# A change to a kernel

A Trainium2 kernel in raw Bass. Each change is traced through the code before it is run; then its result is given, and at the end why.

## The inputs

From the reference program:

~~~python
D_MODEL = 1024
BATCH = 1
SEQ = 512
DEPTH = 2
DEC_BATCH = 8
DEC_SEQ = 8
PAST_LEN = 4096
PAGE_SIZE = 128
R_HEADS = 6
R_DK = 64
R_DV = 64
G_HEADS = 6
G_DK = 32
G_DV = 64
G_RANK = 16
G_NORMALIZER = 16.0
M_HEADS = 4
M_DK = 64
M_DV = 64
CONV_W = 4
R_W = R_HEADS * R_DV
G_W = G_HEADS * G_DV
M_W = M_HEADS * M_DV
D_MIX = R_W + G_W + M_W
X_HEADS = 4
X_HD = D_MODEL // X_HEADS
N_MEM = 256
D_FF = int(math.ceil(8 * D_MODEL / 3 / 256)) * 256
CHUNK = 128
EPS = 1e-6
ROPE_BASE = 10000.0
IN_SIZES = (R_HEADS * R_DK, R_HEADS * R_DK, R_W, R_W,
            G_HEADS * G_DK, G_HEADS * G_DK, G_W, G_W, G_RANK,
            2 * M_HEADS * M_DK, M_W, M_W, M_HEADS, M_HEADS)
D_IN = sum(IN_SIZES)
SPLIT_POINTS = tuple(int(v) for v in np.cumsum(IN_SIZES)[:-1])
kernel_name = 'hybrid_ret_gla_mlstm_step'
~~~

The reference program's inputs, by name, type and shape:

~~~text
x_prompt: float32 [1, 512, 1024]
x_sample: float32 [8, 8, 1024]
state_ret: float32 [2, 8, 6, 64, 64]
state_gla: float32 [2, 8, 6, 32, 64]
state_mlstm_C: float32 [2, 8, 4, 64, 64]
state_mlstm_n: float32 [2, 8, 4, 64]
state_mlstm_m: float32 [2, 8, 4]
state_mlstm_conv: float32 [2, 8, 3, 512]
cache_mem_k: float32 [2, 8, 256, 4, 256]
cache_mem_v: float32 [2, 8, 256, 4, 256]
mem_prompt: float32 [1, 256, 1024]
g_mix: float32 [2, 1024]
w_in: float32 [2, 1024, 3736]
w_ga2: float32 [2, 16, 192]
b_ga: float32 [2, 192]
conv_w: float32 [2, 4, 512]
conv_b: float32 [2, 512]
b_i: float32 [2, 4]
b_f: float32 [2, 4]
g_ret: float32 [2, 384]
g_gla: float32 [2, 384]
g_mlstm: float32 [2, 256]
w_out: float32 [2, 1024, 1024]
g_xattn: float32 [2, 1024]
g_mem: float32 [2, 1024]
w_xq: float32 [2, 1024, 1024]
w_xk: float32 [2, 1024, 1024]
w_xv: float32 [2, 1024, 1024]
w_xo: float32 [2, 1024, 1024]
g_ffn: float32 [2, 1024]
w_gate: float32 [2, 1024, 2816]
w_up: float32 [2, 1024, 2816]
w_down: float32 [2, 2816, 1024]
g_final: float32 [1024]
~~~

## The kernel

This version passes the check below. Parts that the changes do not touch are left out, as marked.

~~~python
import math
from contextlib import ExitStack
import numpy as np
import concourse.bass as bass
from concourse import mybir
from concourse.alu_op_type import AluOpType as ALU
D = 1024
SEQ, DEC_B, DEC_S, PAST = 512, 8, 8, 4096
NS = DEC_B * DEC_S
NT = SEQ + NS
HALF = NT // 2
DEPTH = 2
KB = D // 128
# ... lines 14 to 17 left out
CH = 128
NC = SEQ // CH
PAIRS = 8
Z_PAIRS = (3, 0, 2)
EPS = 1e-6
GROUPS = ((0, 3), (3, 3), (6, 2))
VW = 768 + 4 * 65
STEPS = [(c, g) for c in range(NC + 1) for g in range(3)]
# ... lines 26 to 32 left out
SCORE_BANK, KEY_BANK, LAST_BANK = (0, 6), (4, 5), (2, 3)
# ... lines 34 to 49 left out
COL = {"kd": 0, "kds": 6, "half": 12, "batch": 14, "cd": 22, "cds": 25, "final": 28, "bd4": 36}
NCOL = 40
# ... lines 52 to 54 left out
PER = {
    "split_done": 122,
    "unit_done": 122,     "kv_used": 8, "const_loaded": 64, "masks_loaded": 96, "kdg_ready": 2, "mem_loaded": 16, "vecs_loaded": 16, "xt_loaded": 16, "mem_used": 16,
# ... lines 58 to 60 left out
    "m_stored": 16, "kmem_loaded": 32, "y_stored": 16,
    "wh_ready": 122, "sq_ready": 24, "sq_used": 24, "stat_done": 3, "rs_var": 3, "rs_sqrt": 3,
    "rs_ready": 3, "rtok_done": 1, "rtok_ready": 1, "xh_ready": 24, "xl_ready": 24, "gemm_evac": 106,
    "v_evac": 10, "v_ones": 1, "rope_done": 6, "conv_sum": 4, "conv_out": 4, "conv_saved": 2,
# ... lines 65 to 71 stand in the diff
    "oh_ready": 8, "ol_ready": 8, "as_done": 4, "nmx_ready": 4, "p_exp": 4, "pn_ready": 4, "pt_done": 4,
# ... lines 73 to 79 stand in the diff
    return (CH * c, CH) if c < NC else (SEQ, NS)
class Signal:
    def __init__(self, nc, ctx, name, base=0):
        self.sem = ctx.enter_context(nc.semaphore(name))
        self.name, self.base, self.per, self.count = name, base, PER.get(name, 0), 0
    def tick(self, n=1):
        self.count += n
        return n
    def at(self, layer, k=None):
        return self.base + (self.count if k is None else layer * self.per + k)
def build(nc, t, o):
    ctx = ExitStack()
    with ctx:
        def sig(name, base=0):
            return Signal(nc, ctx, name, base)
# ... lines 95 to 99 left out
        def place(name, shape, at, dt=f32):
            return nc.alloc_sbuf_tensor_at(name, shape, dt, offset=at)
# ... lines 102 to 104 left out
        r_x = region(4 * KB * NT)
# ... lines 106 to 109 left out
        r_xh, r_xl = region(4 * KB * NT), region(4 * KB * NT)
        XH, XL = place("XH", [128, KB, NT], r_xh, f32r), place("XL", [128, KB, NT], r_xl, f32r)
# ... lines 112 to 122 left out
        r_q, r_k, r_g, r_v = region(18432), region(18432), region(18432), region(4 * 5 * VW)
        QT, KT = place("QT", [128, PAIRS, NT], r_q), place("KT", [128, PAIRS, NT], r_k)
        GT, V = place("GT", [128, PAIRS, NT], r_g), place("V", [128, NC + 1, VW], r_v)
# ... lines 126 to 137 left out
        IDENT, ONES = sb("IDENT", [128, 128]), sb("ONES", [128, 128])
# ... lines 139 to 143 left out
        VECS, COLS = sb("VECS", [128, 64]), sb("COLS", [128, NCOL])
# ... lines 145 to 147 left out
        ST = sb("ST", [128, PAIRS, 130])
        r_mix = region(12288)
        SMX = place("SMX", [128, 2, 768], r_mix)
        KTT = place("KTT", [128, 2, 384], r_mix + 6144)
# ... lines 152 to 155 left out
        SW = place("SW", [128, 2, NT], r_mix + 6912)
        r_e = region(9216)
        COS, SIN = place("COS", [128, NT], r_e), place("SIN", [128, NT], r_e + 2304)
# ... lines 159 to 167 stand in the diff
            [r_g + 4096 * i for i in range(4)] + [r_v + 4096 * i for i in range(5)] + [r_mix + 8192]
            + [r_xh + 4096 * i for i in range(4)])]
        FT = place("FT", [128, 4, NT], r_e)
# ... lines 171 to 174 left out
        KG = place("KG", [128, 3, 4, 128], r_kk)
        QB = place("QB", [128, 2, 3, 288], r_kk)
# ... lines 177 to 187 left out
        PS = ctx.enter_context(nc.psum_tensor("PS", [128, 8 * 512], f32))
        def bank(b, lo=0, n=512):
            return PS[:, 512 * b + lo:512 * b + lo + n]
        def heads_of(grp, c):
            return (2 * GROUPS[grp][1], CH) if c < NC else (GROUPS[grp][1], 2 * NS)
        def halves(pair):
            return PS[:, 1024 * pair:1024 * pair + 1024].rearrange("p (h x) -> p h x", h=2)[:, :, 0:HALF]
        def two(ap):
            return ap.rearrange("p (h x) -> p h x", h=2)
        def exponents(par, c):
            if c < NC:
                return bank(SCORE_BANK[par] + 1).rearrange("p (h i) -> p h i", h=4)
            return bank(7, 0, 256)[0:NS].rearrange("p (h i) -> p h i", h=4)
        def output_bank(s):
            return SCORE_BANK[s % 2] + 1 if STEPS[s][0] < NC else LAST_BANK[s % 2]
        def back_place(s):
            if s < 3 * NC - 2:
                return SCORE_BANK[(s + 2) % 2], 0
# ... lines 206 to 211 stand in the diff
            if STEPS[s][0] < NC:
                return KEY_BANK[s % 2]
            return (0, 1, 4)[p] if STEPS[s][1] < 2 else (6, 5, 4)[p]
# ... lines 215 to 217 left out
        def spread(ap, shape, *axes):
            for a in axes:
                ap = ap.unsqueeze(a)
            return ap.broadcast_to(shape)
# ... lines 222 to 232 left out
        mem_used = sig("mem_used")
# ... lines 234 to 293 left out
        gdexp_ready = sig("gdexp_ready")
        gk_diff = sig("gk_diff")
        gk_exp = sig("gk_exp")
# ... lines 297 to 303 stand in the diff
        wi_done = sig("wi_done")
        wi_used = sig("wi_used")
        enm_done = sig("enm_done")
# ... lines 307 to 310 left out
        ma_done = sig("ma_done")
# ... lines 312 to 315 left out
        mb_done = sig("mb_done")
# ... lines 317 to 323 left out
        st_done = sig("st_done")
# ... lines 325 to 352 left out
        swap_done = [sig(f"swap_done{i}") for i in range(2)]
        dve_step = sig("dve_step")
        act_step = sig("act_step")
# ... lines 356 to 362 stand in the diff
                sp.dma_start(XT[:, 2 * i:2 * i + 2, :], t["x"][:, 2 * i:2 * i + 2, :]).then_inc(x_loaded[i].sem, 16)
            sp.dma_start(VECS[:, 0:NVEC], t["vecs"][0]).then_inc(vecs_loaded.sem, 16)
            for l in range(DEPTH):
# ... lines 366 to 380 left out
                def own_values_out(b):
                    r = slice(DEC_S * b, DEC_S * b + DEC_S)
                    sp.dma_start(diag.ap()[r, 0:12, b, :],
                                 V[r, NC, 0:768].rearrange("t (h v) -> t h v", h=12)).then_inc(diag_stored.sem, 16)
                    sp.dma_start(diag.ap()[r, 12:16, b, :],
                                 V[r, NC, 768:VW].rearrange("t (h v) -> t h v", h=4)[:, :, 0:64]).then_inc(diag_stored.sem, 16)
                def own_values_in(pair):
                    loaded = vb_loaded[1 if 3 <= pair < 6 else 0]
                    sp.dma_start(VB[pair][:, :, :, :], diag.ap()[:, 2 * pair:2 * pair + 2, :, :]).then_inc(loaded.sem, 16)
# ... lines 390 to 461 left out
                for n in range(6, MEM_UNITS):
                    sp.wait_ge(mem_used.sem, mem_used.at(l, n - 3))
# ... lines 464 to 470 left out
                sp.wait_ge(mb_done.sem, mb_done.at(l, 9))
                sp.wait_ge(diag_stored.sem, diag_stored.at(l, 256))
                sp.dma_start(SCG[:, :, :, :], t["sc"][l, :, 3:6]).then_inc(scg_loaded.sem, 16)
# ... lines 474 to 485 stand in the diff
                sp.dma_start(o["mem_v"][l], VOUT[:, :, :]).then_inc(vout_stored.sem, 16)
# ... lines 487 to 492 stand in the diff
                                      prompt_state(0, 6, 64, half)).then_inc(st_stored.sem, 16)
                    sp.dma_start(o["p_st"][l, 64 * half:64 * half + 64, 6:8, 0:65],
                                      prompt_state(6, 2, 65, half)).then_inc(st_stored.sem, 16)
                sp.wait_ge(mb_done.sem, mb_done.at(l, 13))
                own_values_in(6)
                own_values_in(7)
                sp.wait_ge(st_done.sem, st_done.at(l, 13))
                sp.dma_start(o["s_st"][l, :, 0:3], SC[:, :, :, :]).then_inc(sc_stored.sem, 16)
                sp.wait_ge(mb_done.sem, mb_done.at(l, 14))
                sp.dma_start(XT[:, :, :], t["x"] if l == 0 else o["y"]).then_inc(xt_loaded.sem, 16)
                units("out", "w_out", 3, 5)
                sp.wait_ge(st_done.sem, st_done.at(l, 14))
                sp.dma_start(o["s_st"][l, :, 3:6], SCG[:, :, :, :]).then_inc(sc_stored.sem, 16)
                sp.wait_ge(st_done.sem, st_done.at(l, 15))
# ... lines 507 to 515 left out
                sp.wait_ge(gated.sem, gated.at(l, len(STEPS)))
# ... lines 517 to 547 left out
        def _(pe):
            def mm(out, lhsT, rhs, start, stop):
                return nc.tensor.matmul(out, lhsT=lhsT, rhs=rhs, start=start, stop=stop)
# ... lines 551 to 556 left out
            for l in range(DEPTH):
# ... lines 558 to 640 left out
                for pp in range(2):
# ... lines 642 to 645 left out
                    last.then_inc(wi_done.sem, 1)
                pe.wait_ge(enm_ready.sem, enm_ready.at(l, 1))
# ... lines 648 to 652 left out
                last.then_inc(enm_done.sem, 1)
# ... lines 654 to 658 left out
                def memory_keys(b):
# ... lines 660 to 665 left out
                    last.then_inc(mem_used.sem, 1)
                def memory_values(n):
# ... lines 668 to 677 left out
                    last.then_inc(mem_used.sem, 1)
# ... lines 679 to 682 left out
                pe.wait_ge(wi_used.sem, wi_used.at(l, 2))
# ... lines 684 to 687 left out
                def scores(s):
                    c, grp = STEPS[s]
                    p0, n = GROUPS[grp]
                    t0, L = chunk_of(c)
                    q = SCORE_BANK[s % 2]
                    if s >= 2:
# ... lines 694 to 701 stand in the diff
                        pe.wait_ge(pre_done.sem, pre_done.at(l, 2 * c + 2 if c < NC else 2 * c + 1))
                        if c == NC:
# ... lines 704 to 716 stand in the diff
                                k = KGS[r, p, :] if grp == 1 else KT[r, p0 + p, t0:t0 + L]
                                b, at = own_scores(grp, e)
                                mm(bank(b, at + 64 * p, L)[0:L], k, QT[r, p0 + p, t0:t0 + L], True, True)
                def keys(s):
                    c, grp = STEPS[s]
                    p0, n = GROUPS[grp]
                    t0, L = chunk_of(c)
                    if grp == 1:
                        pe.wait_ge(kdg_ready.sem, kdg_ready.at(l, 1 if c == 0 else 2))
                    if 2 <= s < 3 * NC + 2:
                        pe.wait_ge(st_done.sem, st_done.at(l, s - 1))
                    kb, at = key_place(s)
                    for p in range(n):
                        src = KDG[:, p, t0:t0 + L] if grp == 1 else KT[:, p0 + p, t0:t0 + L]
                        last = nc.tensor.transpose(bank(kb, at + 128 * p, 128)[0:L], src, IDENT[:, :])
                    last.then_inc(ma_done.sem, 1)
                def outputs(s):
                    c, grp = STEPS[s]
                    p0, n = GROUPS[grp]
                    t0, L = chunk_of(c)
# ... lines 737 to 742 stand in the diff
                        for e in range(2):
                            vcol = 128 * (p0 + p) + 64 * e if grp < 2 else 768 + 130 * p + 65 * e
# ... lines 745 to 753 stand in the diff
                    p0, n = GROUPS[grp]
                    ob, par = output_bank(s), s % 2
                    W = 65 if grp == 2 else 64
# ... lines 757 to 764 left out
                    sm = SMX[0:NS, par, 0:256 * n].rearrange("p (q e i) -> p q e i", q=n, e=2)
                    for p in range(n):
# ... lines 767 to 772 left out
                        for e in range(2):
                            vcol = 128 * (p0 + p) + 64 * e if grp < 2 else 768 + 130 * p + 65 * e
# ... lines 775 to 778 left out
                    if grp >= 1:
                        pe.wait_ge(st_done.sem, st_done.at(l, 3 * NC + grp))
# ... lines 781 to 787 left out
                    last.then_inc(mb_done.sem, 1)
                def back(s):
# ... lines 790 to 796 left out
                    elif s == 3 * NC:
                        pe.wait_ge(sm_ready.sem, sm_ready.at(l, len(STEPS)))
# ... lines 799 to 972 left out
        def _(pool):
            nc.gpsimd.memset(ZERO[:, :], 0.0).then_inc(diag_zero.sem, 1)
            for l in range(DEPTH):
# ... lines 976 to 984 left out
                for s, (c, grp) in enumerate(STEPS):
# ... lines 986 to 988 left out
                    par = 6 * (s % 2)
# ... lines 990 to 1002 left out
        def _(act):
            def do(out, in_, func, **kw):
                return nc.scalar.activation(out, in_, func, **kw)
# ... lines 1006 to 1008 left out
            for l in range(DEPTH):
# ... lines 1010 to 1089 left out
                do(R1[:, :], FM[:, :], ACT.Abs).then_inc(act_step.sem, act_step.tick())
                upper("v", 7)
                act.wait_ge(act_step.sem, act_step.at(l))
                do(R1[:, :], R1[:, :], ACT.Exp, scale=-1.0).then_inc(act_step.sem, act_step.tick())
                act.wait_ge(act_step.sem, act_step.at(l))
                do(R1[:, :], R1[:, :], ACT.Ln, bias=1.0).then_inc(f_exp.sem, 1)
                act.wait_ge(w_diff.sem, w_diff.at(l, 1))
                do(R2[:, :], R2[:, :], ACT.Exp).then_inc(w_ready.sem, 1)
                act.wait_ge(mout_ready.sem, mout_ready.at(l, 1))
                do(IM[:, :], IM[:, :], ACT.Exp).then_inc(enm_ready.sem, 1)
                evacuate_v(1)
                def memory_key_copy(b):
                    stored = kout_stored[b % 2]
                    act.wait_ge(mem_used.sem, mem_used.at(l, b + 1))
                    act.wait_ge(stored.sem, stored.at(l, 16 * (b // 2)))
                    do(KOUT[:, b % 2, :], bank(LAST_BANK[b % 2], 0, NMEM), ACT.Copy).then_inc(mk_out.sem, 1)
                def memory_value_copy(ch):
                    act.wait_ge(mem_used.sem, mem_used.at(l, 12 + 4 * ch))
# ... lines 1108 to 1118 left out
                do(GA[:, :, :], GA[:, :, :], ACT.Exp, scale=-1.0).then_inc(act_step.sem, act_step.tick())
                act.wait_ge(act_step.sem, act_step.at(l))
# ... lines 1121 to 1123 left out
                do(small("gcd", 36), small("gend", 36), ACT.Exp, scale=1.0 / 16).then_inc(act_step.sem, act_step.tick())
                do(KGS[:, :, :], GB[:, :, SEQ:NT], ACT.Exp, scale=-1.0 / 16).then_inc(act_step.sem, act_step.tick())
                do(GA[:, :, :], GB[:, :, :], ACT.Exp, scale=1.0 / 16).then_inc(gexp_ready.sem, 1)
                memory_key_copy(1)
                act.wait_ge(gdiff_ready.sem, gdiff_ready.at(l, 1))
# ... lines 1129 to 1152 stand in the diff
                        do(XH[:, p, :], GT[:, p, :], ACT.Copy).then_inc(oh_ready.sem, 1)
                decay_keys(1)
# ... lines 1155 to 1167 stand in the diff
                        act.wait_ge(dm_ready.sem, dm_ready.at(l, c + 1))
                        d = SMX[0:L, i % 2, 0:512].rearrange("p (q i) -> p q i", q=4)[:, :, 0:L]
                        do(d, d, ACT.Exp).then_inc(dexp_ready.sem, 1)
                    if i == len(STEPS):
                        outputs_upper(0, 3)
                    if i >= 1:
                        s = i - 1
                        n, L = heads_of(STEPS[s][1], STEPS[s][0])
                        w = 64 * n
# ... lines 1177 to 1182 stand in the diff
                outputs_upper(6, 8)
                act.wait_ge(sc_stored.sem, sc_stored.at(l, 48))
                next_norm(1, "xattn", "out")
                root(1)
                def sample_exp(h):
                    act.wait_ge(xmx_ready.sem, xmx_ready.at(l, h + 1))
                    for st in range(2):
                        last = do(SS[:, h, st, :], bank(4 + h, NMEM * st, NMEM), ACT.Exp, scale=1.0 / 16,
                                  bias=small("mxs", 1, 2 * h + st), accum_out=small("sums", 1, 2 * h + st))
                    last.then_inc(xexp_ready.sem, 1)
                def prompt_exp(tc):
# ... lines 1194 to 1196 left out
                    for h in range(4):
                        at = 4 * (tc % 2) + h
                        last = do(PX[:, tc % 2, h, :], bank(2 * (tc % 2) + h // 2, 256 * (h % 2), 256), ACT.Exp,
                                  scale=1.0 / 16, bias=small("mx", 1, at), accum_out=small("sum", 1, at))
# ... lines 1201 to 1207 left out
                def prompt_upper(b):
                    act.wait_ge(pv_done.sem, pv_done.at(l, b + 1))
                    do(XH[:, b, 0:SEQ], bank(b % 4), ACT.Copy).then_inc(ah_ready.sem, 1)
# ... lines 1211 to 1275 left out
        def _(dve):
# ... lines 1277 to 1284 left out
            for l in range(DEPTH):
# ... lines 1286 to 1383 left out
                for b in range(IN_BLOCKS):
# ... lines 1385 to 1397 left out
                    elif b < 18:
# ... lines 1399 to 1402 left out
                        ps = bank(2 * r + 1, SEQ - HALF, NS).rearrange("p (b t) -> p b t", b=DEC_B)
                        last = tt(US[:, j, :, 3:11], ps, rs, ALU.mult)
                    else:
                        dst, scale = (QT, 32 ** -0.5) if b % 2 == 0 else (KT, 1.0)
# ... lines 1407 to 1449 left out
                ts(KT[:, 6:8, :], KT[:, 6:8, :], 0.125, None, ALU.mult).then_inc(conv_scaled.sem, 1)
# ... lines 1451 to 1457 left out
                dve.wait_ge(gate_ready.sem, gate_ready.at(l, PAIRS))
                ts(FM[:, :], FM[:, :], BIF[:, 1:2], None, ALU.add).then_inc(dve_step.sem, dve_step.tick())
                dve.wait_ge(dve_step.sem, dve_step.at(l))
                ts(IM[:, :], IM[:, :], BIF[:, 0:1], None, ALU.add).then_inc(f_ready.sem, 1)
# ... lines 1462 to 1464 left out
                V_.tensor_tensor_scan(R2[:, :], MRESET[:, :], FM[:, :], 0.0, ALU.mult, ALU.add).then_inc(dve_step.sem, dve_step.tick())
# ... lines 1466 to 1474 left out
                V_.tensor_tensor_scan(R1[:, :], MNEG[:, :], IM[:, :], 0.0, ALU.add, ALU.max).then_inc(dve_step.sem, dve_step.tick())
# ... lines 1476 to 1483 left out
                ts(R2[:, 0:CH], R1[:, 0:CH], -1.0, None, ALU.mult).then_inc(dve_step.sem, dve_step.tick())
                for c in range(1, NC):
                    ts(R2[:, CH * c:CH * c + CH], R1[:, CH * c:CH * c + CH], -1.0, R1[:, CH * c - 1:CH * c],
                            ALU.mult, ALU.add).then_inc(dve_step.sem, dve_step.tick())
                tt(R2[:, SEQ:NT].rearrange("p (b t) -> p b t", b=DEC_B),
                                    spread(M0[:, :], [4, DEC_B, DEC_S], 2),
# ... lines 1490 to 1495 stand in the diff
                dve.wait_ge(dve_step.sem, dve_step.at(l))
                V_.memset(ROWS[32:36, :], 1.0).then_inc(dve_step.sem, dve_step.tick())
                V_.tensor_copy(ROWS[0:4, :], FM[:, :]).then_inc(dve_step.sem, dve_step.tick())
                ts(ROWS[64:68, :], R1[:, :], -1.0, None, ALU.mult).then_inc(dve_step.sem, dve_step.tick())
                V_.tensor_copy(RHS[0:4, :, :], spread(COLS[0:4, COL["bd4"]:COL["bd4"] + 4], [4, 4, 128], 2)).then_inc(dve_step.sem, dve_step.tick())
                dve.wait_ge(masks_loaded.sem, 6 * 16)
                for p in range(3):
                    tt(QI[:, p, 0:SEQ].rearrange("p (c i) -> p c i", c=NC),
                            QT[:, p, 0:SEQ].rearrange("p (c i) -> p c i", c=NC),
                            spread(QD[:, p, :], [128, NC, CH], 1), ALU.mult).then_inc(dve_step.sem, dve_step.tick())
                    last = tt(QI[:, p, SEQ:NT].rearrange("p (b i) -> p b i", b=DEC_B),
                              QT[:, p, SEQ:NT].rearrange("p (b i) -> p b i", b=DEC_B),
# ... lines 1508 to 1511 left out
                for pp in range(2):
                    dve.wait_ge(wi_done.sem, wi_done.at(l, pp + 1))
                    b0 = (6, 0)[pp]
                    wi = PS[:, 512 * b0:512 * b0 + 1024].rearrange("p (h x) -> p h x", h=2)
                    tt(two(QI[:, 6 + pp, :]), wi[:, :, 0:HALF], two(QT[:, 6 + pp, :]), ALU.mult).then_inc(dve_step.sem, dve_step.tick())
# ... lines 1517 to 1521 left out
                    V_.tensor_copy(
                        small("mscale", 8, 12 * pp + NC),
                        wi[:, 1, at:at + NS].rearrange("p (b t) -> p b t", b=DEC_B)[:, :, 7]).then_inc(wi_used.sem, 1)
                dve.wait_ge(enm_done.sem, enm_done.at(l, 1))
# ... lines 1526 to 1531 left out
                for p in range(3):
                    V_.tensor_tensor_scan(GB[:, p, :], GRESET[:, :], ZB[:, p, :], 0.0, ALU.mult, ALU.add).then_inc(dve_step.sem, dve_step.tick())
# ... lines 1534 to 1539 left out
                V_.tensor_copy(gend[:, :, 0:NC], chunks[:, :, :, CH - 1]).then_inc(dve_step.sem, dve_step.tick())
# ... lines 1541 to 1576 left out
                def before_end(s):
# ... lines 1578 to 1580 left out
                    t0, L = chunk_of(c)
# ... lines 1582 to 1597 left out
                V_.tensor_copy(QT[:, 3:6, SEQ:NT], QI[:, 3:6, SEQ:NT]).then_inc(dve_step.sem, dve_step.tick())
                stt(KGS[:, :, :], KGS[:, :, :], CAP, KT[:, 3:6, SEQ:NT], ALU.min, ALU.mult).then_inc(dve_step.sem, dve_step.tick())
                V_.memset(V[:, :, 768:VW].rearrange("p c (h v) -> p c h v", h=4)[:, :, :, 64:65], 1.0).then_inc(v_ones.sem, 1)
                dve.wait_ge(gdexp_ready.sem, gdexp_ready.at(l, 1))
                tt(QT[:, 3:6, 0:SEQ], QT[:, 3:6, 0:SEQ], ZD[:, :, :], ALU.mult).then_inc(g_ready.sem, 1)
                before_end(1)
                def decayed_keys(start, stop):
                    dve.wait_ge(gk_exp.sem, gk_exp.at(l, 1))
                    tt(KDG[:, :, start:stop], KDG[:, :, start:stop], KT[:, 3:6, start:stop], ALU.mult).then_inc(kdg_ready.sem, 1)
                decayed_keys(0, CH)
                def mask_scores(s, meanwhile):
                    c, grp = STEPS[s]
                    p0, n = GROUPS[grp]
                    L, q, par = chunk_of(c)[1], SCORE_BANK[s % 2], s % 2
                    kb, ka = key_place(s)
                    sm = SMX[0:L, par, 0:256 * n].rearrange("p (h i) -> p h i", i=CH)[:, :, 0:L]
                    kt = KTT[0:L, par, 0:128 * n]
                    if s >= 2:
                        dve.wait_ge(mb_done.sem, mb_done.at(l, s - 1))
                        dve.wait_ge(ss_ready.sem, ss_ready.at(l, s - 1))
                        dve.wait_ge(st_done.sem, st_done.at(l, s - 1))
                    if grp == 2:
                        dve.wait_ge(d_ready.sem, d_ready.at(l, c + 1))
                        if c == NC:
                            dve.wait_ge(ma_done.sem, ma_done.at(l, s + 1))
                        d = SMX[0:L, par, 0:512].rearrange("p (q i) -> p q i", q=4)[:, :, 0:L]
                        mask = (NMASK if c < NC else NMASKS)[0:L, 0:L]
                        stt(d, exponents(par, c), 0.0,
                                               spread(mask, [L, 4, L], 1), ALU.min, ALU.add).then_inc(dm_ready.sem, 1)
                        meanwhile()
                        dve.wait_ge(dexp_ready.sem, dexp_ready.at(l, c + 1))
                    dve.wait_ge(ma_done.sem, ma_done.at(l, s + 1))
                    head = [L, n, 2, 64]
                    if grp == 2:
# ... lines 1632 to 1634 left out
                        else:
                            V_.tensor_reduce(small("wk", 4)[0:L], d.rearrange("p q (b t) -> p q b t", b=DEC_B)[:, :, :, 7],
                                                AX.X, ALU.add).then_inc(dve_step.sem, dve_step.tick())
                            dve.wait_ge(dve_step.sem, dve_step.at(l))
                            wk = small("wk", 4)[0:L].rearrange("p (q e) -> p q e", e=2).unsqueeze(3)
                        tt(kt.rearrange("p (q e d) -> p q e d", q=n, e=2), keys, wk.broadcast_to(head), ALU.mult).then_inc(dve_step.sem, dve_step.tick())
                        dve.wait_ge(dve_step.sem, dve_step.at(l))
                    else:
                        keys = bank(kb, ka, 384)[0:L]
                        if grp == 0:
                            kd = COLS[0:L, COL["kd" if c < NC else "kds"]:COL["kd" if c < NC else "kds"] + 6]
                            tt(kt.rearrange("p (h d) -> p h d", h=6), keys.rearrange("p (h d) -> p h d", h=6),
# ... lines 1647 to 1661 stand in the diff
                                return x.rearrange("p (q e) i -> p q e i", e=2)[:, :, e, :]
                            b, at = own_scores(grp, e)
                            last = tt(of_head(sm), bank(b, at, 64 * n)[0:L].rearrange("p (q i) -> p q i", q=n),
# ... lines 1665 to 1667 left out
                    if grp == 0 and c == NC:
                        last.then_inc(dve_step.sem, dve_step.tick())
                        dve.wait_ge(dve_step.sem, dve_step.at(l))
                        last = tt(sm, sm, spread(CMASKS[:, :], [L, 2 * n, L], 1), ALU.mult)
# ... lines 1672 to 1674 left out
                def take_outputs(s):
                    c, grp = STEPS[s]
                    ob, par = output_bank(s), s % 2
                    n, L = heads_of(grp, c)
                    dve.wait_ge(mb_done.sem, mb_done.at(l, s + 1))
                    if s >= 2:
                        dve.wait_ge(mx_done.sem, mx_done.at(l, s - 1))
                    if grp < 2:
                        V_.tensor_copy(OC[0:L, par, 0:64 * n], bank(ob, 0, 64 * n)[0:L]).then_inc(oc_ready.sem, 1)
                    else:
# ... lines 1685 to 1693 left out
                        tt(OC[0:L, par, 0:64 * n].rearrange("p (h v) -> p h v", h=n), od[:, :, 0:64],
                                              spread(den, [L, n, 64], 2), ALU.mult).then_inc(oc_ready.sem, 1)
                def update_state(s):
                    c, grp = STEPS[s]
                    p0, n = GROUPS[grp]
                    par = s % 2
# ... lines 1700 to 1720 stand in the diff
                    if grp == 0:
                        for p in range(n):
                            last = stt(SC[:, p, :, :].rearrange("p b v -> p (b v)"), SC[:, p, :, :].rearrange("p b v -> p (b v)"),
                                       COLS[:, COL["cds"] + p:COL["cds"] + p + 1], bank(update_bank(s, p)), ALU.mult, ALU.add)
                            if p < n - 1:
                                last.then_inc(dve_step.sem, dve_step.tick())
                    elif grp == 1:
                        cd = small("gcd", 36).rearrange("p (q c) -> p q c", q=3)[:, :, NC:NC + DEC_B]
                        tt(SCG[:, :, :, :], SCG[:, :, :, :], spread(cd, [128, 3, DEC_B, 64], 3), ALU.mult).then_inc(dve_step.sem, dve_step.tick())
                        dve.wait_ge(dve_step.sem, dve_step.at(l))
                        for p in range(n):
                            last = tt(SCG[:, p, :, :], bank(update_bank(s, p)).rearrange("p (b v) -> p b v", b=DEC_B), SCG[:, p, :, :],
# ... lines 1733 to 1735 left out
                    else:
                        cd = small("mscale", 24).rearrange("p (q c) -> p q c", q=2)[:, :, NC:NC + DEC_B]
                        tt(SCM[:, :, :, :], SCM[:, :, :, :], spread(cd, [128, 2, DEC_B, 65], 3), ALU.mult).then_inc(dve_step.sem, dve_step.tick())
                        dve.wait_ge(dve_step.sem, dve_step.at(l))
                        for p in range(n):
                            tt(SCM[:, p, :, 0:64], bank(update_bank(s, p)).rearrange("p (b v) -> p b v", b=DEC_B),
                                    SCM[:, p, :, 0:64], ALU.add).then_inc(dve_step.sem, dve_step.tick())
                        last = tt(SCM[:, :, :, 64], bank(update_bank(s, 2), 0, 16).rearrange("p (q b) -> p q b", q=2),
                                  SCM[:, :, :, 64], ALU.add)
                    last.then_inc(st_done.sem, 1)
                def clear_own_queries():
                    dve.wait_ge(ma_done.sem, ma_done.at(l, 3 * NC - 1))
                    V_.memset(QB[:, :, :, :], 0.0).then_inc(dve_step.sem, dve_step.tick())
                    dve.wait_ge(dve_step.sem, dve_step.at(l))
                def place_own_queries(grp):
                    p0, n = GROUPS[grp]
                    if grp == 2:
                        dve.wait_ge(mb_done.sem, mb_done.at(l, 3 * NC + 1))
                    for h in range(2):
                        own = QB[:, grp % 2, 0:n, 128 * h:128 * h + 160].rearrange("p q (j s) -> p q j s", s=40)[:, :, :, 0:8]
# ... lines 1756 to 1760 left out
                def gate(s):
# ... lines 1762 to 1764 left out
                    p0, n = GROUPS[grp]
                    t0, L = chunk_of(c)
# ... lines 1767 to 1769 left out
                    ps = bank(bk, at, w * n).rearrange("p (q i) -> p q i", q=n)
# ... lines 1771 to 1894 left out
                for h in range(4):
                    dve.wait_ge(xh2_ready.sem, xh2_ready.at(l, h + 1))
                    own = XH[:, 2 * h:2 * h + 2, SEQ:NT].rearrange("p d (s t) -> p d s t", t=DEC_S)
# ... lines 1898 to 1948 left out
def constants():
# ... lines 1950 to 1961 left out
    own = (si >= sj) & (si // DEC_S == sj // DEC_S)
# ... lines 1963 to 1991 left out
def kernel(**inputs):
# ... lines 1993 to 2018 left out
    both = np.concatenate([a["state_ret"], gla], 2)
# ... lines 2020 to 2033 left out
    data = {
        "x": x.T.reshape(KB, 128, NT).transpose(1, 0, 2),
        "mem": a["mem_prompt"][0].T.reshape(KB, 128, NMEM).transpose(1, 0, 2),
        "w_xk": column_units(a["w_xk"]), "w_xv": row_units(a["w_xv"]), "w_in": column_units(w_in),
        "w_v": row_units(np.concatenate([vr, vg, vm], 2)), "w_out": column_units(a["w_out"]),
        "w_xq": column_units(a["w_xq"]), "w_xo": column_units(a["w_xo"]),
# ... lines 2040 to 2077 left out
~~~

## The check

Each version is built for the chip and then run in the instruction-level simulator with its race detector on. The run must end, and the outputs must be finite and agree with the reference within bounds. A version can fail by a data race, a semaphore race, a deadlock, NaN or inf, wrong values, a read of memory that it has not written, or a refusal by the build. The simulator fills memory that was never written with NaN and refuses most reads of bytes that still belong to an earlier tile.

## Change 1, to the kernel above

~~~diff
--- before.py
+++ after.py
@@ -65,7 +65,7 @@
     "gate_sig": 8, "gate_ready": 8, "hist_used": 1, "z_done": 3, "za_ready": 3, "zb_ready": 3, "ga_ready": 1,
     "m_ready": 1, "r_ready": 1, "conv_scaled": 1, "gscan_ready": 1, "gexp_ready": 1, "gdiff_ready": 1,
     "gdexp_ready": 1, "gk_diff": 1, "gk_exp": 1, "g_ready": 1, "f_ready": 1, "f_exp": 1,
-    "qe_ready": 12, "w_diff": 1, "w_ready": 1, "enm_ready": 1, "wi_done": 2, "wi_used": 2, "enm_done": 1,
+    "sd_ready": 9, "w_diff": 1, "w_ready": 1, "enm_ready": 1, "wi_done": 2, "wi_used": 2, "enm_done": 1,
     "mout_ready": 1, "pre_sub": 4, "pre_exp": 4, "pre_done": 9, "ma_done": 15, "d_ready": 5, "dm_ready": 5,
     "dexp_ready": 5, "sm_ready": 15, "mb_done": 15, "oc_ready": 15, "sqo_ready": 15, "ss_ready": 15,
     "pw_ready": 15, "on_ready": 15, "mx_done": 15, "gated": 15, "st_done": 15, "qb_ready": 3,
@@ -73,7 +73,7 @@
     "pt_ready": 4, "pv_done": 8, "ah_ready": 8, "al_ready": 8, "xs_out": 4, "qz_ready": 2, "xt_done": 4,
     "xmx_ready": 4, "xexp_ready": 4, "xp_done": 4, "xpt_ready": 4, "xh2_ready": 4,
     "xl2_ready": 4, "x_read": 14, "gu_s": 22, "gu_h": 22, "hh_ready": 22, "hl_ready": 22, "fin_ready": 9, "qz_zero": 1,  "swap_done0": 192, "swap_done1": 192,
-    "dve_step": 217, "act_step": 5, "pool_step": 15,
+    "dve_step": 217, "act_step": 4, "pool_step": 15,
 }
 PER.update({f"piece_loaded{i}": 16 * (KV_AT.count(i) + MEM_AT.count(i)) for i in range(KV_SLOTS)})
 def chunk_of(c):
@@ -159,9 +159,9 @@
         GRESET, MRESET = place("GRESET", [128, NT], r_e + 4608), place("MRESET", [4, NT], r_e + 6912)
         MNEG, W2 = place("MNEG", [4, NT], r_e), place("W2", [16, 384], r_e + 2304)
         VB = [place(f"VB{i}", [64, 2, DEC_B, 64], at) for i, at in enumerate(
-            (r_v + 6144, r_e, r_e + 4096, r_xl, r_x, r_x + 4096, r_v + 6144, r_e))]
+            (r_v + 6144, r_e, r_x, r_xl, r_x + 4096, r_x + 8192, r_v + 6144, r_e))]
+        SCP = place("SCP", [128, PAIRS, 65], r_e + 4096)
         SS = place("SS", [128, 4, 2, NMEM], r_e)
-        QE = place("QE", [128, 2, 3, 2, CH], r_e)
         QZ = place("QZ", [128, KB, DEC_B, 32], r_mix)
         PTS = place("PTS", [128, 4, 4, 128], r_kk)
         KV = [place(f"KV{i}", [128, 1024], at) for i, at in enumerate(
@@ -206,6 +206,10 @@
             return ((3, 0), (2, 256), (7, 0), (7, 192), (7, 384))[s - 3 * NC + 2]
         def key_place(s):
             return (KEY_BANK[s % 2], 0) if s < 3 * NC + 2 else (7, 256)
+        def scores_place(s, e):
+            if STEPS[s][1] < 2:
+                return SCORE_BANK[s % 2] + e, 0
+            return ((SCORE_BANK[s % 2], 0), (KEY_BANK[s % 2], 256))[e]
         def own_scores(grp, e):
             return ((e, 0), (6 + e, 0), (6 - e, 0))[grp]
         def update_bank(s, p):
@@ -297,7 +301,7 @@
         g_ready = sig("g_ready")
         f_ready = sig("f_ready")
         f_exp = sig("f_exp")
-        qe_ready = sig("qe_ready")
+        sd_ready = sig("sd_ready")
         w_diff = sig("w_diff")
         w_ready = sig("w_ready")
         enm_ready = sig("enm_ready")
@@ -356,7 +360,7 @@
         pool_step = sig("pool_step")
         block = ctx.enter_context(nc.Block())
         def prompt_state(p0, n, w, half):
-            return ST[64 * half:64 * half + 64, p0:p0 + n, w * half:w * half + w]
+            return SCP[64 * half:64 * half + 64, p0:p0 + n, 0:w]
         @block.sync
         def _(sp):
             def tokens_in(i):
@@ -474,12 +478,10 @@
                 own_values_in(0)
                 sp.wait_ge(pre_sub.sem, pre_sub.at(l, 4))
                 own_values_in(3)
-                sp.wait_ge(ma_done.sem, ma_done.at(l, 12))
                 own_values_in(1)
+                sp.wait_ge(mem_used.sem, mem_used.at(l, 16))
                 own_values_in(2)
-                sp.wait_ge(mem_used.sem, mem_used.at(l, 16))
                 own_values_in(4)
-                own_values_in(5)
                 sp.wait_ge(mb_done.sem, mb_done.at(l, 12))
                 sp.dma_start(SCM[:, :, :, :], t["scm"][l]).then_inc(scm_loaded.sem, 16)
                 sp.wait_ge(mv_out.sem, mv_out.at(l, 2))
@@ -487,6 +489,7 @@
                 for stored in kout_stored:
                     sp.wait_ge(stored.sem, stored.at(l, 64))
                 sp.wait_ge(vout_stored.sem, vout_stored.at(l, 16))
+                own_values_in(5)
                 sp.wait_ge(st_done.sem, st_done.at(l, 3 * NC))
                 for half in range(2):
                     sp.dma_start(o["p_st"][l, 64 * half:64 * half + 64, 0:6, 0:64],
@@ -694,8 +697,8 @@
                         pe.wait_ge(oc_ready.sem, oc_ready.at(l, min(s - 1, 12)))
                     if s >= 4:
                         pe.wait_ge(gated.sem, gated.at(l, s - 3))
-                    if c < NC:
-                        pe.wait_ge(qe_ready.sem, qe_ready.at(l, s + 1))
+                    if grp == 2 and 2 <= s < 3 * NC:
+                        pe.wait_ge(st_done.sem, st_done.at(l, s - 1))
                     if grp == 1 and c < NC:
                         pe.wait_ge(pre_done.sem, pre_done.at(l, 2 * c + 1))
                     elif grp == 2:
@@ -704,13 +707,19 @@
                             pe.wait_ge(sm_ready.sem, sm_ready.at(l, s))
                         mm(exponents(s % 2, c), ROWS[0:36, t0:t0 + L], RHS[0:36, :, 0:L], True, True).then_inc(d_ready.sem, 1)
                     for p in range(n):
-                        both = bank(q + p // 2, 256 * (p % 2), 256).rearrange("p (e i) -> p e i", e=2)
                         if grp == 1 and c < NC:
                             for i in range(4):
-                                w = slice(32 * i, 32 * i + 32)
-                                mm(both[:, :, w], KG[:, p, i, :], QE[:, s % 2, p, :, w], True, True)
+                                for e in range(2):
+                                    r = slice(64 * e, 64 * e + 64)
+                                    b, at = scores_place(s, e)
+                                    mm(bank(b, at + CH * p + 32 * i, 32), KG[r, p, i, :],
+                                       QT[r, p0 + p, t0 + 32 * i:t0 + 32 * i + 32], True, True)
                         elif c < NC:
-                            mm(both, KT[:, p0 + p, t0:t0 + L], QE[:, s % 2, p, :, :], True, True)
+                            for e in range(2):
+                                r = slice(64 * e, 64 * e + 64)
+                                b, at = scores_place(s, e)
+                                mm(bank(b, at + CH * p, CH), KT[r, p0 + p, t0:t0 + L], QT[r, p0 + p, t0:t0 + L],
+                                   True, True)
                         else:
                             for e in range(2):
                                 r = slice(64 * e, 64 * e + 64)
@@ -737,6 +746,8 @@
                     ob, par = output_bank(s), s % 2
                     W = 65 if grp == 2 else 64
                     pe.wait_ge(sm_ready.sem, sm_ready.at(l, s + 1))
+                    if c >= 1:
+                        pe.wait_ge(sd_ready.sem, sd_ready.at(l, s - 2))
                     sm = SMX[:, par, 0:256 * n].rearrange("p (q e i) -> p q e i", q=n, e=2)
                     for p in range(n):
                         mm(bank(ob, 2 * W * p, 2 * W), QI[:, p0 + p, t0:t0 + L], ST[:, p0 + p, 0:2 * W], True, False)
@@ -745,9 +756,11 @@
                             mm(bank(ob, 2 * W * p + W * e, W)[0:L], sm[0:L, p, e, 0:L],
                                V[0:L, c, vcol:vcol + W], False, e == 1)
                     for p in range(n):
-                        vcol = 128 * (p0 + p) if grp < 2 else 768 + 130 * p
-                        last = mm(bank(update_bank(s, p), 2 * W * p, 2 * W), KTT[:, par, 128 * p:128 * p + 128],
-                                  V[:, c, vcol:vcol + 2 * W], True, True)
+                        for e in range(2):
+                            vcol = 128 * (p0 + p) + 64 * e if grp < 2 else 768 + 130 * p + 65 * e
+                            r = slice(64 * e, 64 * e + 64)
+                            last = mm(bank(update_bank(s, p), W * p, W)[r], KTT[:, par, 128 * p + 64 * e:128 * p + 64 * e + 64],
+                                      V[:, c, vcol:vcol + W], True, True)
                     last.then_inc(mb_done.sem, 1)
                 def own_outputs(s):
                     grp = STEPS[s][1]
@@ -1129,24 +1142,21 @@
                 do(ZD[:, :, :], ZD[:, :, :], ACT.Exp, scale=1.0 / 16).then_inc(gdexp_ready.sem, 1)
                 act.wait_ge(gk_diff.sem, gk_diff.at(l, 1))
                 do(KDG[:, :, :], KDG[:, :, :], ACT.Exp, scale=1.0 / 16).then_inc(gk_exp.sem, 1)
-                do(QE[:, :, :, :, :].rearrange("p a q e i -> p (a q e) i"), spread(IDENT[:, :], [128, 12, CH], 1),
-                   ACT.Copy, scale=0.0).then_inc(act_step.sem, act_step.tick())
                 memory_key_copy(2)
                 memory_key_copy(3)
                 def decay_keys(s):
                     if s < len(STEPS) and STEPS[s][1] == 1 and STEPS[s][0] < NC:
                         act.wait_ge(pre_sub.sem, pre_sub.at(l, STEPS[s][0] + 1))
                         do(KG[:, :, :, :], KG[:, :, :, :], ACT.Exp, scale=1.0 / 16).then_inc(pre_exp.sem, 1)
-                def queries_apart(s):
-                    if s < 3 * NC:
-                        c, grp = STEPS[s]
-                        p0, n = GROUPS[grp]
-                        if s >= 2:
-                            act.wait_ge(ma_done.sem, ma_done.at(l, s - 1))
-                        for e in range(2):
-                            r = slice(64 * e, 64 * e + 64)
-                            last = do(QE[r, s % 2, 0:n, e, :], QT[r, p0:p0 + n, CH * c:CH * c + CH], ACT.Copy)
-                        last.then_inc(qe_ready.sem, 1)
+                def state_apart(s):
+                    p0, n = GROUPS[STEPS[s][1]]
+                    W = 65 if STEPS[s][1] == 2 else 64
+                    act.wait_ge(st_done.sem, st_done.at(l, s + 1))
+                    act.wait_ge(mb_done.sem, mb_done.at(l, s + 1))
+                    for half in range(2):
+                        r = slice(64 * half, 64 * half + 64)
+                        last = do(ST[r, p0:p0 + n, W * half:W * half + W], SCP[r, p0:p0 + n, 0:W], ACT.Copy)
+                    last.then_inc(sd_ready.sem, 1)
                 def outputs_upper(start, stop):
                     act.wait_ge(gated.sem, gated.at(l, 3 * NC + start // 3 + 1))
                     for p in range(start, stop):
@@ -1155,13 +1165,11 @@
                 act.wait_ge(act_step.sem, act_step.at(l))
                 act.wait_ge(g_ready.sem, g_ready.at(l, 1))
                 memory_key_copy(4)
-                queries_apart(0)
                 for i in range(len(STEPS) + 1):
                     if 2 <= i < 5:
                         memory_key_copy(3 + i)
                     elif i == 8 or i == 12:
                         memory_value_copy(i // 4 - 2)
-                    queries_apart(i + 1)
                     if i < len(STEPS) and STEPS[i][1] == 2:
                         c = STEPS[i][0]
                         L = chunk_of(c)[1]
@@ -1177,6 +1185,8 @@
                         act.wait_ge(oc_ready.sem, oc_ready.at(l, s + 1))
                         do(KTT[0:L, s % 2, 0:w], OC[0:L, s % 2, 0:w], ACT.Square).then_inc(sqo_ready.sem, 1)
                     decay_keys(i + 3)
+                    if 2 <= i <= 3 * NC - 2:
+                        state_apart(i - 2)
                     if 3 * NC <= i < 3 * NC + SPLIT_SLOTS:
                         upper("out", i - 3 * NC)
                 outputs_upper(3, 6)
@@ -1490,6 +1500,7 @@
                                     R1[:, SEQ:NT].rearrange("p (b t) -> p b t", b=DEC_B), ALU.subtract).then_inc(w_diff.sem, 1)
                 dve.wait_ge(st_stored.sem, st_stored.at(l, 0))
                 V_.memset(ST[:, :, :], 0.0).then_inc(dve_step.sem, dve_step.tick())
+                V_.memset(SCP[:, :, :], 0.0).then_inc(dve_step.sem, dve_step.tick())
                 dve.wait_ge(unit_done.sem, unit_done.at(l, U0["v"] + 8))
                 V_.memset(ROWS[0:36, :], 0.0).then_inc(dve_step.sem, dve_step.tick())
                 V_.memset(RHS[:, :, :], 0.0).then_inc(dve_step.sem, dve_step.tick())
@@ -1647,15 +1658,23 @@
                                     spread(kd, [L, 6, 64], 2), ALU.mult).then_inc(dve_step.sem, dve_step.tick())
                         else:
                             V_.tensor_copy(kt, keys).then_inc(dve_step.sem, dve_step.tick())
-                    ps = PS[0:L, 512 * q:512 * q + 256 * n].rearrange("p (h i) -> p h i", i=CH)[:, :, 0:L]
                     if grp == 0:
                         m = RD[0:L, :, 0:L]
                     elif grp == 1:
                         m = spread((CMASK if c < NC else CMASKS)[0:L, 0:L], [L, 2 * n, L], 1)
                     else:
                         m = sm
-                    if c < NC:
-                        last = tt(sm, ps, m, ALU.mult)
+                    if c < NC and grp < 2:
+                        ps = PS[:, 512 * q:512 * q + 1024].rearrange("p (e x) -> p e x", e=2)[:, :, 0:CH * n]
+                        last = tt(sm.rearrange("p (q e) i -> p q e i", e=2), ps.rearrange("p e (q i) -> p q e i", q=n),
+                                  m.rearrange("p (q e) i -> p q e i", e=2), ALU.mult)
+                    elif c < NC:
+                        for e in range(2):
+                            b, at = scores_place(s, e)
+                            own = sm.rearrange("p (q e) i -> p q e i", e=2)[:, :, e, :]
+                            last = tt(own, bank(b, at, CH * n).rearrange("p (q i) -> p q i", q=n), own, ALU.mult)
+                            if e == 0:
+                                last.then_inc(dve_step.sem, dve_step.tick())
                     else:
                         for e in range(2):
                             def of_head(x):
@@ -1700,21 +1719,19 @@
                     W = 65 if grp == 2 else 64
                     dve.wait_ge(st_done.sem, st_done.at(l, s))
                     if c < NC:
-                        st = ST[:, p0:p0 + n, 0:2 * W]
-                        u = bank(update_bank(s, 0), 0, 2 * W * n).rearrange("p (q e v) -> p q e v", q=n, e=2)
-                        tmp = SMX[:, par, 0:2 * W * n]
-                        tt(tmp.rearrange("p (q e v) -> p q e v", q=n, e=2), u,
-                                COLS[:, COL["half"]:COL["half"] + 2].unsqueeze(1).unsqueeze(3).broadcast_to([128, n, 2, W]),
-                                ALU.mult).then_inc(dve_step.sem, dve_step.tick())
+                        st = SCP[:, p0:p0 + n, 0:W]
+                        u = bank(update_bank(s, 0), 0, W * n).rearrange("p (q v) -> p q v", q=n)
+                        if c >= 2:
+                            dve.wait_ge(sd_ready.sem, sd_ready.at(l, s - 2))
                         if grp == 0:
                             cd = COLS[:, COL["cd"]:COL["cd"] + 3]
                         elif grp == 1:
                             cd = small("gcd", 36).rearrange("p (q c) -> p q c", q=3)[:, :, c]
                         else:
                             cd = small("mscale", 24).rearrange("p (q c) -> p q c", q=2)[:, :, c]
-                        tt(st, st, spread(cd, [128, n, 2 * W], 2), ALU.mult).then_inc(dve_step.sem, dve_step.tick())
+                        tt(st, st, spread(cd, [128, n, W], 2), ALU.mult).then_inc(dve_step.sem, dve_step.tick())
                         dve.wait_ge(dve_step.sem, dve_step.at(l))
-                        tt(st, st, tmp.rearrange("p (q v) -> p q v", q=n), ALU.add).then_inc(st_done.sem, 1)
+                        tt(st, u, st, ALU.add).then_inc(st_done.sem, 1)
                         return
                     loaded = (sc_loaded, scg_loaded, scm_loaded)[grp]
                     dve.wait_ge(loaded.sem, loaded.at(l, 16))
~~~

### Trace

1. The diff in order:
 - `PER`: `qe_ready` gives way to `sd_ready: 9`; `act_step` goes 5 to 4; `dve_step` stays 217.
 - Placement: VB2, VB4 and VB5 move to `r_x`, `r_x + 4096`, `r_x + 8192`; `SCP [128, 8, 65]` appears at `r_e + 4096`; `QE` at `r_e` goes.
 - `scores_place`: group 2, e=1 uses `KEY_BANK[s % 2]` from column 256.
 - SP: prompt state is stored from SCP; the `ma_done` 12 wait is dropped; VB2 waits `mem_used` 16; VB5 moves behind `vout_stored`.
 - PE `scores`: K=64 matmuls per head; group 2 waits `st_done` s-1. PE `outputs`: waits `sd_ready` s-2; update products are 64-partition outputs.
 - ACT: zeroing of QE and `queries_apart` go; `state_apart` comes in.
 - DVE: memset of SCP; two-bank mask product; compact update on SCP.

2. Counts. `state_apart(i - 2)` runs for i=2..10, so s=0..8, nine increments, equal to `sd_ready: 9`. `outputs` waits for s=3..11 ask for 1..9. `update_state` for s=6..11 asks for 4..9. `act_step` and `dve_step` are printed only through `tick()` and `at(l)` with k None, which use the running count and not PER. Printed ACT ticks before the change were already six against a constant of 5, so the constant is not binding there.

3. Does the ST hand-over order its accesses? At s=3, `outputs(3)` reads ST group 0 after `sd_ready` 1, which is `state_apart(0)`. That copy waited `st_done` 1 and `mb_done` 1, so SCP is updated and `outputs(0)` has finished reading ST. At s=11, the wait of 9 is `state_apart(8)`. For the SCP overwrite at s=3 there is no direct wait (`if c >= 2`), but its input bank comes from `outputs(3)`, which itself waited for `sd_ready` 1. The exact DVE call order is left out; `take_outputs` waits `mb_done` s+1.

4. Deadlock? ACT at i=2 does the group 2 exponent, squares s=1, then copies state 0. It needs `oc_ready` 2 and `st_done` 1. PE `outputs(3)` needs that copy. None of those inputs needs `outputs(3)`. At i=10 the copy is of s=8, needed by `outputs(11)`; the same shape, no cycle in the printed lines.

5. PSUM for scores. Groups 0 and 1 put e=0 (rows 0-63) in bank q and e=1 (rows 64-127) in bank q+1. The Trainium skill's PSUM page says that different row tiles must not write one bank together; the banks differ here, 0/1 or 6/7. For group 2, n=2, e=0 fills bank q 0..255 and e=1 fills the key bank 256..511, while keys use 0..255 and exponents bank q+1. The previous occupant of the key bank is update s-2, read before `st_done` s-1; `pe.wait_ge(st_done.sem, st_done.at(l, s - 1))` covers it.

6. DVE shapes. For groups 0 and 1, PS is viewed `[128, 2, 128n]` and rearranged to `p q e i`, matching `sm` and `m`. The group 2 product runs per head in place. Each instruction has one PSUM input.

7. Update products. `bank(..., W * p, W)[r]` has 64 output partitions at start 0 or 64, K=128. Group 0 uses columns 0..191; group 2 uses 0..129. `start=True` clears bits per bank and written quadrant, and no group accumulates there, so the halves do not disturb each other. Head e of the decayed keys lands on partitions 64e.., which is the compact form. `st` and `u` are both `[128, n, W]`.

8. VB moves. VB1 at `r_e` covers bytes 0..4095, and SCP starts at 4096. The dropped `ma_done` 12 wait guarded QE, which is gone. VB2 and VB4 sit in `r_x` after `mem_used` 16, as VB4 did. VB5 sits behind the memory value stores. Whatever else lives in `r_x` is in lines left out.

9. Bytes of SCP: 8 * 65 * 4 = 2080, so `r_e` 4096..6175. Who else lives there? `GRESET, MRESET = place("GRESET", [128, NT], r_e + 4608), ...`: NT is 576, so GRESET is 4608..6911. The overlap is 4608..6175, 1568 bytes, the first 392 columns of GRESET. SIN ends at 4607.

10. Is GRESET dead when SCP is zeroed? `V_.memset(SCP[:, :, :], 0.0)` stands right after the ST memset, before ROWS and RHS are filled. Much later on the same engine comes `V_.tensor_tensor_scan(GB[:, p, :], GRESET[:, :], ZB[:, p, :], 0.0, ALU.mult, ALU.add)` for p=0..2. So the read follows the memset. Several waits on `dve_step` lie between them, so the scan sees completed zeros. The old QE also covered GRESET, but its zeroing on ACT stood after `gk_diff`, past the scan.

11. Could GRESET be loaded between? Its DMA is in lines left out. MRESET is read by the R2 scan before the memset. No printed line reloads GRESET afterwards, and nothing in the change moves a load behind the memset. If its load were merely unordered with the memset, the result would be a race instead.

12. Effect. Where GRESET should be 1, the scan computes state * 0 + ZB, so for columns 0..391 GB is the single step log decay instead of the sum over the chunk. Chunks 0 to 2 and the first 8 columns of chunk 3 lose their accumulation. `gend`, `gcd`, GA, ZD and KDG all come from GB, so the gated linear attention outputs and its prompt state are finite but wrong. Zero times a finite state brings no NaN.

13. The end of life of SCP. `SS` occupies `r_e` 0..8191 and FT all of the region. The prompt-state DMAs read SCP after `st_done` 12 and raise `st_stored`. `sample_exp` writes SS after `xmx_ready`; the printed ACT wait is `sc_stored` 48. Do the earlier SP DMAs finish by then? The DMA page says issue order gives no completion order. The only printed wait on `st_stored` is on DVE before the next memset. A wait may stand in the lines left out, and so may the first writer's; this is a possible data race, which the detector would report ahead of the comparison.

14. Weighing. The synchronisation of `sd_ready`, the score banks and the update shapes closes. The memset over GRESET ahead of its scan is visible in printed lines and damages both layers on every schedule. The reuse of SCP bytes by SS may depend on hidden waits. The forecast is failure by wrong values in the gated group, with a data race as the main alternative.

Verdict before the run: it gives wrong values (chance of passing: 6 in 100).

### Result

The version read memory that it had not written, or went out of bounds.

~~~text
RuntimeError: Attempt to read data for sbuf tensor GRESET_112 (id: 69) accessed memory that's potentially conflicting with
  - SCP_124 (line 101, 
~~~

## Trying a fix

Steps 9 and 10 found this fault: GRESET_112 is the scan's operand, and SCP_124 the tile that the early memset wrote; the message is cut after SCP's "line 101". With `SCP` over GRESET, zeroing must follow the GRESET scans. If step 13's suspicion is right, the reuse by SS also needs a wait on `st_stored`.

~~~diff
--- before.py
+++ after.py
@@ -1192,4 +1192,5 @@
                 outputs_upper(3, 6)
                 outputs_upper(6, 8)
+                act.wait_ge(st_stored.sem, st_stored.at(l, 64))
                 act.wait_ge(sc_stored.sem, sc_stored.at(l, 48))
                 next_norm(1, "xattn", "out")
@@ -1501,5 +1502,4 @@
                 dve.wait_ge(st_stored.sem, st_stored.at(l, 0))
                 V_.memset(ST[:, :, :], 0.0).then_inc(dve_step.sem, dve_step.tick())
-                V_.memset(SCP[:, :, :], 0.0).then_inc(dve_step.sem, dve_step.tick())
                 dve.wait_ge(unit_done.sem, unit_done.at(l, U0["v"] + 8))
                 V_.memset(ROWS[0:36, :], 0.0).then_inc(dve_step.sem, dve_step.tick())
@@ -1612,4 +1612,6 @@
                 dve.wait_ge(gdexp_ready.sem, gdexp_ready.at(l, 1))
                 tt(QT[:, 3:6, 0:SEQ], QT[:, 3:6, 0:SEQ], ZD[:, :, :], ALU.mult).then_inc(g_ready.sem, 1)
+                V_.memset(SCP[:, :, :], 0.0).then_inc(dve_step.sem, dve_step.tick())
+                dve.wait_ge(dve_step.sem, dve_step.at(l))
                 before_end(1)
                 def decayed_keys(start, stop):
~~~

The memset now follows `gdexp_ready`, whose chain likely rests on the finished scans, and its own wait completes it before `update_state(0)`. The tick total is unchanged. Four prompt-state DMAs give `st_stored` 64 a layer, if its left-out PER entry agrees, and none needs this ACT wait. Remaining risks are a hidden tile or earlier writer in `r_e`, and a fault in the score banks or VB moves that the first error hid. Chance of passing: 73 in 100.

The patched version passed the check.

The run confirms that zeroing `SCP` behind the `gdexp_ready` wait removes the refused read; a chip run was not made. The patch cures the fault and gives up none of the change. It does not prove that `SS` "needs" the `st_stored` wait: an ordering may stand in left-out lines, and the total awaited in layer 1 rests on a left-out `PER` entry. That wait and the added `dve_step` wait were not tested alone.

## Why change 1 failed

The Vector engine zeroes `SCP`, which lies over the first 392 columns of `GRESET`, before its own scans read `GRESET`. The deciding rule is the stated check: the simulator refuses most reads of bytes that belong to another tile, whatever they hold, this scan's among them. Before the change the Activation engine zeroed `QE` only after its `gk_diff` wait, and no printed write to that tile came before the scan. On a chip, by the code, the early zeros would leave `GB` finite and wrong.

The trace in hindsight. Steps 9 and 10 reached the cause. Step 9 did not count the overlap with `SIN`: `SCP` starts at byte 4096, so the last 512 bytes of `SIN`, 4096 to 4607, lie under it too. The message does not name `SIN`, and its last read is in left-out lines. Step 12 went wrong: it followed the values to "finite but wrong" and assumed that the simulator would let the read proceed. The memset and the scans stand in program order on one engine, so by the printed lines the refusal was due at the first scan of layer 0 on every schedule, before any output is compared. Step 14 repeated the error.

Step 13 is right that a race would be reported ahead of the comparison, but one at `SS` would come long after the scan. Its suspicion is not confirmed: the failing run stopped before that point, and the patched version carries an `st_stored` wait, so its pass does not show that the wait was missing.

Step 3 closed too easily. It leaned on the bank input, but the first write to `SCP` in `update_state`, `tt(st, st, spread(cd, [128, n, W], 2), ALU.mult)`, does not read that bank. The order for `c == 1` rests on the call order, which step 3 itself calls left out, so step 14 had no ground to say that the synchronisation of `sd_ready` closes. The patched version keeps `if c >= 2` and passed, so no run shows a fault there.

To carry over. When a new buffer is placed by offset in a shared region, compute its byte range against every tenant and find each tenant's last read relative to the new buffer's first write. If a tenant's read follows that write and its bytes were not written again for that tenant in between, this simulator refuses most such reads, whatever value they would return.
